# A change to a kernel

A Trainium2 kernel in Tile for eight cores. Each change is traced through the code before it is run; then its result is given, and at the end why.

## The inputs

From the reference program:

~~~python
D_MODEL = 1024
BATCH = 1
SEQ = 256
DEPTH = 2
N_MIXERS = 2
N_HEADS = 16
HEAD_DIM = D_MODEL // N_HEADS
D_ATTN = N_HEADS * HEAD_DIM
DILATED_GROUPS = ((128, 1), (512, 4), (2048, 16))
N_GROUPS = len(DILATED_GROUPS)
BLOCK = 128
D_FF = 7 * D_MODEL // 2
N_EXPERTS = 8
TOP_K = 2
RMS_EPS = 1e-6
kernel_name = 'hybrid_dilated_stickbreaking_moe'
_drawn_inputs = setup_float32
def setup_float32(seed: int = 0) -> dict:
    key = jax.random.key(0)
    ks = jax.random.split(key, 14)
    n_a = (DEPTH + 1) // 2
    n_b = DEPTH // 2
    def w(k, shape, fan_in):
        return jax.random.normal(k, shape, jnp.float32) * (fan_in ** -0.5)
    return {
        'x': jax.random.normal(ks[0], (BATCH, SEQ, D_MODEL), jnp.float32),
        'mix_norm': 1.0 + 0.02 * jax.random.normal(ks[1], (DEPTH, D_MODEL), jnp.float32),
        'ffn_norm': 1.0 + 0.02 * jax.random.normal(ks[2], (DEPTH, D_MODEL), jnp.float32),
        'dil_w_in': w(ks[3], (n_a, D_MODEL, N_GROUPS * 3 * D_ATTN), D_MODEL),
        'dil_w_out': w(ks[4], (n_a, D_ATTN, D_MODEL), D_ATTN),
        'sb_w_qkv': w(ks[5], (n_b, D_MODEL, 3 * D_ATTN), D_MODEL),
        'sb_w_out': w(ks[6], (n_b, D_ATTN, D_MODEL), D_ATTN),
        'ffn_w_gate_up': w(ks[7], (n_a, D_MODEL, 2 * D_FF), D_MODEL),
        'ffn_w_down': w(ks[8], (n_a, D_FF, D_MODEL), D_FF),
        'moe_w_router': w(ks[9], (n_b, D_MODEL, N_EXPERTS), D_MODEL),
        'moe_w_gate_up': w(ks[10], (n_b, N_EXPERTS, D_MODEL, 2 * D_FF), D_MODEL),
        'moe_w_down': w(ks[11], (n_b, N_EXPERTS, D_FF, D_MODEL), D_FF),
        'final_norm': 1.0 + 0.02 * jax.random.normal(ks[12], (D_MODEL,), jnp.float32),
    }
def setup_float32(seed=0):
    import zlib
    import numpy as np
    out = dict(_drawn_inputs(seed))
    spreads = {}
    factors = {}
    for name, (base, spread) in spreads.items():
        noise = np.random.default_rng([zlib.crc32(name.encode()), seed]).standard_normal(out[name].shape)
        drawn = base * np.exp(spread * noise) if base else spread * noise
        out[name] = __import__('jax').numpy.asarray(drawn.astype(out[name].dtype))
    for name, factor in factors.items():
        out[name] = (out[name] * factor).astype(out[name].dtype)
    return out
def setup_inputs():
    return {k: jnp.asarray(v).astype(jnp.bfloat16) for k, v in setup_float32(0).items()}
~~~

## The kernel

This version passes the check below.

~~~python
import numpy as np
import ml_dtypes
from concourse import mybir
import concourse.bass as bass
BF = mybir.dt.bfloat16
F32 = mybir.dt.float32
I32 = mybir.dt.int32
AF = mybir.ActivationFunctionType
OP = mybir.AluOpType
AX = mybir.AxisListType
ALL = [list(range(8))]
NEG = -1e30
EPS = 1e-6
def input_shard_spec():
    m = ("core_a", "core_b", "hbm")
    return {
        "moe_w_gate_up": (None, m, None, None),
        "moe_w_down": (None, m, None, None),
        "dil_w_out": (None, m, None),
        "sb_w_out": (None, m, None),
        "ffn_w_down": (None, m, None),
    }
def _consts():
    bf = ml_dtypes.bfloat16
    i = np.arange(128)
    ident = np.eye(128, dtype=np.float32)
    maskT = np.where(i[:, None] < i[None, :], 0.0, NEG).astype(np.float32)
    ntri = np.where(i[:, None] >= i[None, :], -1.0, 0.0).astype(np.float32)
    none_ = -np.ones((128, 128), np.float32)
    mean = np.full((128, 128), 1.0 / 1024, np.float32)
    ones = np.ones((128, 128), np.float32)
    sut = np.where(i[:, None] < i[None, :], 1.0, 0.0).astype(np.float32)
    cst = np.stack([ident, maskT, ntri, none_, mean, ones, sut], 1).astype(bf)
    sl = 2.0 ** (-8.0 * np.arange(1, 17) / 16)
    mb = np.zeros((8, 128, 2, 2, 3, 128), np.float32)
    for o in range(2):
        rel = o * 128 + i[:, None] - i[None, :]
        for g, dil in enumerate((1, 4, 16)):
            ok = (rel >= 0) & (rel % dil == 0)
            if g == 0:
                ok &= rel <= 128
            for hd in range(16):
                mb[hd // 2, :, hd % 2, o, g] = np.where(ok, -sl[hd] * rel, NEG)
    mb = mb.reshape(8 * 128, 2 * 2 * 384).astype(bf)
    onehot = np.zeros((8, 128, 8), np.float32)
    for e in range(8):
        onehot[e, :, e] = 1
    onehot = onehot.reshape(1024, 8)
    iota = np.broadcast_to(np.arange(256, dtype=np.float32), (128, 256)).copy()
    return cst, mb, onehot, iota
def kernel(tc, ins, outs):
    nc = tc.nc
    out = outs[0]
    V, S, T, G = nc.vector, nc.scalar, nc.tensor, nc.gpsimd
    ET = mybir.EngineType
    cst_np, mb_np, oh_np, iota_np = _consts()
    cst_d = nc.inline_tensor(cst_np)
    mb_d = nc.inline_tensor(mb_np)
    oh_d = nc.inline_tensor(oh_np)
    iota_d = nc.inline_tensor(iota_np)
    pid = nc.sync.partition_id()
    with tc.sbuf_pool(name="w", bufs=1) as W, tc.sbuf_pool(name="s", bufs=1) as P:
        x = ins["x"]
        class Region:
            def __init__(self, m, nm):
                self.t = W.tile([128, 4096], BF, name=f"{nm}{m}", tag=f"wg{m}")
                self.o = 0
            def cut(self, shape, dt=BF):
                n = int(np.prod(shape[1:])) * (2 if dt == F32 else 1)
                ap = self.t[0:shape[0], self.o:self.o + n]
                self.o += n
                assert self.o <= 4096
                if dt == F32:
                    ap = ap.bitcast(F32)
                if len(shape) == 3:
                    ap = ap.rearrange("p (a b) -> p a b", a=shape[1])
                if len(shape) == 4:
                    ap = ap.rearrange("p (a b c) -> p a b c", a=shape[1], b=shape[2])
                return ap
        Z7, Z8, Z9, Z10, Z11, Z12, Z13 = (Region(m, "z") for m in range(7, 14))
        xt = Z13.cut([128, 2, 1024])
        xn = Z13.cut([128, 2, 1024])
        hnT = Z12.cut([128, 8, 256])
        junk = Z12.cut([128, 1024])
        xo = Z12.cut([128, 1024])
        prs = [Z11.cut([128, 3, 384]) for _ in range(2)]
        mb = Z11.cut([128, 2, 2, 384])
        yT = Z11.cut([128, 256])
        pts = [Z10.cut([128, 3, 384]) for _ in range(2)]
        kT = Z10.cut([128, 3, 256])
        dgs = [Z10.cut([128, 2, 128]) for _ in range(2)]
        qA, qB = (Z9.cut([128, 3, 256]) for _ in range(2))
        vA, vB = (Z9.cut([128, 2, 3, 128]) for _ in range(2))
        kS, vS, yT2 = (Z9.cut([128, 256]) for _ in range(3))
        zms = [Z8.cut([128, 384], F32) for _ in range(2)]
        zxs, sps, ats = ([Z8.cut([128, 384]) for _ in range(2)] for _ in range(3))
        hid = Z7.cut([112, 4, 256])
        fsg = [Z7.cut([112, 256], F32) for _ in range(4)]
        idt = P.tile([128, 128], BF, name="idt")
        cst = P.tile([128, 6, 128], BF, name="cst")
        graw = P.tile([128, 128], BF, name="graw")
        oh = P.tile([128, 8], F32, name="oh")
        iota = P.tile([128, 256], F32, name="iota")
        wr16 = P.tile([128, 8, 8], BF, name="wr16")
        slab0 = W.tile([128, 7, 1024], BF, name="slab0", tag="sl0")
        slab1 = W.tile([128, 2, 8, 448], BF, name="slab1", tag="sl1")
        slab2 = W.tile([128, 7, 1024], BF, name="slab2", tag="sl2")
        slab3 = W.tile([128, 7, 1024], BF, name="slab3", tag="sl3")
        def win(g, q):
            c = q * 3 + g
            sl = slab0[:, c, :] if c < 7 else slab2[:, c - 7, :]
            return sl.rearrange("p (k c) -> p k c", k=8)
        wo = slab2[:, 2, :]
        fd = slab2[0:112, 3:7, :]
        fgu = slab1
        def sqkv(q):
            return slab3[:, q, :].rearrange("p (k c) -> p k c", k=8)
        so = slab3[:, 3, :]
        V.memset(xo[:], 0.0)
        V.memset(graw[:], 0.0)
        SYNC = mybir.DependencyInfo(mybir.DependencyClass.Sync, mybir.DependencyReason.DATA)
        def dma(**kw):
            return tc.keep_in_program_order(nc.sync.dma_start(**kw))
        def act_set(name):
            tc.keep_in_program_order(S.preload_act_table_set(name))
        LNEXP, SILU = "natural_log_exp_and_others", "silu_and_others"
        act_set(LNEXP)
        for b in range(2):
            dma(out=xt[:, b, :], in_=x[0, b * 128:(b + 1) * 128, :])
        dma(out=idt[:], in_=cst_d[:, 0, :])
        dma(out=graw[0:16, :], in_=ins["mix_norm"].rearrange("l (f p) -> (l f) p", p=128))
        dma(out=graw[16:32, :], in_=ins["ffn_norm"].rearrange("l (f p) -> (l f) p", p=128))
        dma(out=graw[32:40, :], in_=ins["final_norm"].rearrange("(f p) -> f p", p=128))
        w_in = ins["dil_w_in"]
        def load_win(g, q):
            dma(out=win(g, q), in_=w_in[0, :, bass.ds(pid * 128 + (g * 3072 + q * 1024), 128)].rearrange("(k p) c -> p k c", p=128))
        for g in range(3):
            for q in range(2):
                load_win(g, q)
        dma(out=mb[:], in_=mb_d[bass.ds(pid * 128, 128), :].rearrange("p (h o f) -> p h o f", h=2, o=2))
        for g in range(3):
            load_win(g, 2)
        dma(out=wo, in_=ins["dil_w_out"][0, :, :])
        dma(out=xo[0:32, :], in_=x[0, bass.ds(pid * 32, 32), :])
        dma(out=cst[:], in_=cst_d[:, 1:7, :])
        wgu = ins["ffn_w_gate_up"]
        for kh in range(2):
            for u in range(2):
                dma(out=fgu[:, u, kh * 4:(kh + 1) * 4, :],
                    in_=wgu[0, kh * 512:(kh + 1) * 512, bass.ds(pid * 448 + u * 3584, 448)].rearrange("(k p) c -> p k c", p=128))
        dma(out=fd, in_=ins["ffn_w_down"][0, :, :].rearrange("(j p) f -> p j f", p=112))
        wq, mw, md = ins["sb_w_qkv"], ins["moe_w_gate_up"], ins["moe_w_down"]
        stream = []
        for q in (1, 0, 2):
            stream.append((1.46, lambda q=q: dma(
                out=sqkv(q), in_=wq[0, :, bass.ds(pid * 128 + q * 1024, 128)].rearrange("(k p) c -> p k c", p=128))))
        stream.append((0.8, lambda: dma(out=so, in_=ins["sb_w_out"][0, :, :])))
        stream.append((0.5, lambda: [
            dma(out=oh[:], in_=oh_d[bass.ds(pid * 128, 128), :]),
            dma(out=iota[:], in_=iota_d[:, :]),
            dma(out=wr16[:], in_=ins["moe_w_router"][0, :, :].rearrange("(k p) e -> p k e", p=128))][0]))
        wg = {}
        def ld_wg(m, u, kh):
            if m not in wg:
                wg[m] = W.tile([128, 2, 8, 256], BF, name=f"wg{m}", tag=f"wg{m}")
            return dma(out=wg[m][:, u, kh * 4:(kh + 1) * 4, :],
                       in_=mw[0, 0, kh * 512:(kh + 1) * 512, u * 3584 + m * 256:u * 3584 + (m + 1) * 256].rearrange("(k p) c -> p k c", p=128))
        for m in range(14):
            for u in range(2):
                for kh in range(2):
                    stream.append((0.8, lambda m=m, u=u, kh=kh: ld_wg(m, u, kh)))
        wd = {}
        def ld_wd(m, kq):
            if m not in wd:
                wd[m] = W.tile([128, 28, 256], BF, name=f"wd{m}", tag=f"sl{m}")
            return dma(out=wd[m][:, kq * 7:(kq + 1) * 7, :],
                       in_=md[0, 0, kq * 896:(kq + 1) * 896, m * 256:(m + 1) * 256].rearrange("(k p) c -> p k c", p=128))
        for m in range(4):
            for kq in range(4):
                stream.append((1.4, lambda m=m, kq=kq: ld_wd(m, kq)))
        def pump(us, after=None):
            first = True
            while stream and us > 0:
                t, th = stream.pop(0)
                d = th()
                if first and after is not None:
                    tc.add_manual_dep(d.ins, after.ins.name, SYNC)
                first = False
                us -= t
        maskT, ntri, none_, mean, ones, sut = (cst[:, j, :] for j in range(6))
        ident = idt[:]
        hT = P.tile([128, 8, 32], F32, name="hT")
        gT = P.tile([128, 5, 8], F32, name="gT")
        ev = [P.tile([128, 8, 256], BF, name=f"ev{j}") for j in range(2)]
        rs = P.tile([128, 8, 256], BF, name="rs")
        part = P.tile([128, 8, 256], BF, name="part")
        hn16 = [P.tile([128, 256], BF, name=f"hn16_{j}") for j in range(2)]
        xtok = P.tile([32, 1024], BF, name="xtok")
        xall = ev[0][:].rearrange("p (b r) f -> p b (r f)", b=2)
        gate = P.tile([32, 8], F32, name="gate")
        gall = P.tile([128, 2, 8], F32, name="gall")
        yfin = xtok
        yall = ev[1][:].rearrange("p (b r) f -> p b (r f)", b=2)
        eps = P.tile([128, 1], F32, name="eps")
        G.memset(eps[:], EPS)
        G.memset(qA[64:128], 0.0)
        G.memset(qB[0:64], 0.0)
        G.memset(vA[:, :, :, 64:128], 0.0)
        G.memset(vB[:, :, :, 0:64], 0.0)
        sgs = [P.tile([128, 256], F32, name=f"msg{i}") for i in range(2)]
        for i in range(2):
            G.memset(sgs[i][:], 0.0)
        last = {}
        def rms_rstd(outt, ms):
            n = outt.shape[0]
            tmp = P.tile(list(outt.shape), F32, name="rtmp", tag="rtmp", bufs=2)
            last["ln"] = S.activation(tmp[:], ms, AF.Ln, bias=eps[0:n])
            last["rstd"] = S.activation(outt, tmp[:], AF.Exp, scale=-0.5)
        def add_res(r):
            V.tensor_tensor(out=hT[:].rearrange("p f t -> p (f t)"), in0=hT[:].rearrange("p f t -> p (f t)"), in1=r, op=OP.add)
        def owner_norm(ps_pool, gi, out16):
            sq = P.tile([128, 8, 32], BF, name=f"sq{gi}", tag="sq")
            V.tensor_tensor(out=sq[:], in0=hT[:], in1=hT[:], op=OP.mult)
            hg = P.tile([128, 8, 32], F32, name=f"hg{gi}", tag="hg")
            G.tensor_tensor(out=hg[:], in0=hT[:], in1=gT[:, gi, :].unsqueeze(2).to_broadcast([128, 8, 32]), op=OP.mult)
            ms = ps_pool.tile([128, 512], F32, name=f"ms{gi}", tag="mm")
            for f in range(8):
                T.matmul(ms[:, 0:32], mean, sq[:, f, :], start=(f == 0), stop=(f == 7))
            rstd = P.tile([128, 32], F32, name=f"rstd{gi}", tag="rstd")
            rms_rstd(rstd[:], ms[:, 0:32])
            V.tensor_tensor(out=out16.rearrange("p (f t) -> p f t", f=8), in0=hg[:],
                            in1=rstd[:].unsqueeze(1).to_broadcast([128, 8, 32]), op=OP.mult)
        def evac(i, o, inn):
            return V.tensor_copy(o, inn) if i % 2 == 0 else S.copy(o, inn)
        def put_part(ps_pool, lhs, rhs, nk, part_t):
            evs = []
            for j in range(4):
                ps = ps_pool.tile([128, 512], F32, name="po", tag="mm")
                for ff in range(2):
                    f = 2 * j + ff
                    for k in range(nk):
                        T.matmul(ps[:, ff * 256:(ff + 1) * 256], lhs(k, f), rhs(k), start=(k == 0), stop=(k == nk - 1))
                dst = part_t.rearrange("p s (f t) -> p f s t", f=8)[:, 2 * j:2 * j + 2]
                evs.append(evac(j, dst, ps[:].rearrange("p (f s t) -> p f s t", f=2, s=8)))
            return evs
        ss = P.tile([128, 2], F32, name="ss")
        rs0 = P.tile([128, 2], F32, name="rs0")
        for b in range(2):
            S.activation(junk[:], xt[:, b, :], AF.Square, scale=1.0 / 32, accum_out=ss[:, b:b + 1])
            rms_rstd(rs0[:, b:b + 1], ss[:, b:b + 1])
            V.tensor_scalar(out=xn[:, b, :], in0=xt[:, b, :], scalar1=rs0[:, b:b + 1], scalar2=None, op0=OP.mult)
        with tc.psum_pool(name="pt", bufs=1) as PT:
            gps = PT.tile([128, 128], BF, name="gps")
            T.transpose(gps[:], graw[:], ident)
            V.tensor_copy(gT[:], gps[:, 0:40].rearrange("p (a f) -> p a f", a=5))
            for f in range(8):
                tp = PT.tile([128, 256], BF, name="tp", tag="tp", bufs=4)
                for b in range(2):
                    T.transpose(tp[:, b * 128:(b + 1) * 128], xn[:, b, f * 128:(f + 1) * 128], ident)
                if f % 2 == 0:
                    V.tensor_scalar(out=hnT[:, f, :], in0=tp[:], scalar1=gT[:, 0, f:f + 1], scalar2=None, op0=OP.mult)
                else:
                    S.activation(hnT[:, f, :], tp[:], AF.Copy, scale=gT[:, 0, f:f + 1])
        shared = [rs[:]] + [e[:] for e in ev] + [gall[:]]
        with tc.collective(replica_groups=ALL, shared_outs=shared, sems=9) as cc:
            sems = list(cc.sems)
            def exchange_sum(j, pool):
                inc = cc.remote_dma_broadcast_einops(rs[:], part[:], remote_sem=sems[j], rearrange="R p S f -> S p R f")
                cc.wait_inc(sems[j], inc, acquire=[rs[:]])
                ps = pool.tile([128, 512], F32, name="rsum", tag="mm")
                for r in range(8):
                    T.matmul(ps[:, 0:256], ident, rs[:, r, :], start=(r == 0), stop=(r == 7))
                add_res(ps[:, 0:256])
            def all_gather(j, dst, src, pat, sizes=None):
                inc = cc.remote_dma_broadcast_einops(dst, src, remote_sem=sems[j], repeat=pat, sizes=sizes)
                cc.wait_inc(sems[j], inc, acquire=[dst])
            with tc.psum_pool(name="pa", bufs=1) as PA:
                for g in range(3):
                    for q in range(2):
                        ps = PA.tile([128, 512], F32, name="qk", tag="mm", bufs=2)
                        for k in range(8):
                            T.matmul(ps[:, 0:256], win(g, q)[:, k, :], hnT[:, k, :], start=(k == 0), stop=(k == 7))
                        if q == 0:
                            V.tensor_scalar(out=qA[0:64, g, :], in0=ps[0:64, 0:256], scalar1=0.125, scalar2=None, op0=OP.mult)
                            S.activation(qB[64:128, g, :], ps[64:128, 0:256], AF.Copy, scale=0.125)
                        else:
                            evac(g, kT[:, g, :], ps[:, 0:256])
                sc = []
                for h in range(2):
                    qh = (qA, qB)[h]
                    s_ = PA.tile([128, 3, 512], F32, name="sc", tag="sc", bufs=2)
                    for bank, (o, qb, kb) in enumerate(((0, 0, 0), (1, 1, 0), (0, 1, 1))):
                        T.matmul(s_[:, bank, 0:384], ident, mb[:, h, o, :], start=True, stop=False)
                        for g in range(3):
                            T.matmul(s_[:, bank, g * 128:(g + 1) * 128], qh[:, g, qb * 128:(qb + 1) * 128],
                                     kT[:, g, kb * 128:(kb + 1) * 128], start=False, stop=(g == 2))
                    sc.append(s_)
                for b in range(2):
                    ps = PA.tile([128, 512], F32, name="vps", tag="mm", bufs=2)
                    for g in range(3):
                        for k in range(8):
                            T.matmul(ps[:, g * 128:(g + 1) * 128], hnT[:, k, b * 128:(b + 1) * 128], win(g, 2)[:, k, :],
                                     start=(k == 0), stop=(k == 7))
                    pv = ps[:, 0:384].rearrange("p (g c) -> p g c", g=3)
                    V.tensor_copy(vA[:, b, :, 0:64], pv[:, :, 0:64])
                    S.copy(vB[:, b, :, 64:128], pv[:, :, 64:128])
                for h in range(2):
                    s_ = sc[h]
                    nmx = P.tile([128, 2], F32, name=f"nmx{h}")
                    z = P.tile([128, 2], F32, name=f"z{h}")
                    rz = P.tile([128, 2], F32, name=f"rz{h}")
                    pr, dg = prs[h], dgs[h]
                    for j, bk in enumerate((slice(0, 1), slice(1, 3))):
                        V.tensor_reduce(out=nmx[:, j:j + 1], in_=s_[:, bk, 0:384], axis=AX.XY, op=OP.max, negate=True)
                        S.activation(pr[:, bk, :], s_[:, bk, 0:384], AF.Exp, bias=nmx[:, j:j + 1], accum_out=z[:, j:j + 1])
                        V.reciprocal(rz[:, j:j + 1], z[:, j:j + 1])
                        V.tensor_scalar(out=dg[:, j, :], in0=ident, scalar1=rz[:, j:j + 1], scalar2=None, op0=OP.mult)
                    tp = PA.tile([128, 3, 512], F32, name="ptp", tag="sc", bufs=2)
                    pt = pts[h]
                    for g in range(3):
                        for bank in range(3):
                            T.matmul(tp[:, g, bank * 128:(bank + 1) * 128], pr[:, bank, g * 128:(g + 1) * 128],
                                     dg[:, min(bank, 1), :], start=True, stop=True)
                        evac(g + h, pt[:, g, :], tp[:, g, 0:384])
                yps = PA.tile([128, 512], F32, name="yps", tag="mm", bufs=2)
                for h in range(2):
                    vh = (vA, vB)[h]
                    for g in range(3):
                        T.matmul(yps[:, 0:256], vh[:, 0, g, :], pts[h][:, g, 0:256], start=(h == 0 and g == 0), stop=False)
                        T.matmul(yps[:, 128:256], vh[:, 1, g, :], pts[h][:, g, 256:384], start=False, stop=(h == 1 and g == 2))
                V.tensor_copy(yT[:], yps[:, 0:256])
            with tc.psum_pool(name="pb", bufs=4) as PB:
                e = put_part(PB, lambda k, f: wo[:, f * 128:(f + 1) * 128], lambda k: yT[:], 1, part[:])
                for f in range(8):
                    tp = PB.tile([128, 256], BF, name="tpo", tag="zt", bufs=4)
                    T.transpose(tp[:, 0:128], xo[:, f * 128:(f + 1) * 128], ident)
                    V.tensor_copy(hT[:, f, :], tp[:, 0:32])
                pump(2.5, e[0])
                exchange_sum(0, PB)
                owner_norm(PB, 2, hn16[0][:])
                act_set(SILU)
                pump(7, last["rstd"])
                all_gather(4, ev[0][:], hn16[0][:], "R p f -> S p R f")
                rhs0 = ev[0][:].rearrange("p r (f t) -> p f r t", f=8)
                for j in range(4):
                    gu = PB.tile([112, 2, 256], F32, name="gu", tag="mm")
                    for u in range(2):
                        for k in range(8):
                            T.matmul(gu[:, u, :], fgu[:, u, k, j * 112:(j + 1) * 112], rhs0[:, k], start=(k == 0), stop=(k == 7))
                    sg = fsg[j]
                    S.activation(sg[:], gu[:, 0, :], AF.Silu)
                    V.tensor_tensor(out=hid[:, j, :], in0=sg[:], in1=gu[:, 1, :], op=OP.mult)
                e = put_part(PB, lambda k, f: fd[:, k, f * 128:(f + 1) * 128], lambda k: hid[:, k, :], 4, part[:])
                pump(2.5, e[1])
                act_set(LNEXP)
                exchange_sum(1, PB)
                owner_norm(PB, 1, hn16[1][:])
                pump(7, last["rstd"])
                all_gather(5, ev[1][:], hn16[1][:], "R p f -> S p R f")
                rhs1 = ev[1][:].rearrange("p r (f t) -> p f r t", f=8)
                for q in (1, 0):
                    ps = PB.tile([128, 512], F32, name="qk2", tag="mm")
                    for k in range(8):
                        T.matmul(ps[:, 0:256], sqkv(q)[:, k, :], rhs1[:, k], start=(k == 0), stop=(k == 7))
                    if q == 0:
                        V.tensor_scalar(out=qA[0:64, 0, :], in0=ps[0:64, 0:256], scalar1=0.125, scalar2=None, op0=OP.mult)
                        S.activation(qB[64:128, 0, :], ps[64:128, 0:256], AF.Copy, scale=0.125)
                    else:
                        V.tensor_copy(kS[:], ps[:, 0:256])
                zts, lts = [], []
                for rep in range(2):
                    for h in range(2):
                        qh = (qA, qB)[h][:, 0, :]
                        zt = PB.tile([128, 512], F32, name="zt", tag="zt", bufs=4)
                        T.matmul(zt[:, 0:256], kS[:, 0:128], qh, start=True, stop=False)
                        T.matmul(zt[:, 256:384], kS[:, 128:256], qh[:, 128:256], start=False, stop=False)
                        T.matmul(zt[:, 0:128], ident, maskT, start=False, stop=False)
                        T.matmul(zt[:, 256:384], ident, maskT, start=False, stop=(rep == 0))
                        (zts, lts)[rep].append(zt)
                for h in range(2):
                    zm, zx, sp = zms[h], zxs[h], sps[h]
                    V.tensor_scalar(out=zm[:], in0=zts[h][:, 0:384], scalar1=60.0, scalar2=None, op0=OP.min)
                    V.tensor_scalar(out=zx[:], in0=zts[h][:, 0:384], scalar1=60.0, scalar2=60.0, op0=OP.max, op1=OP.subtract)
                    S.activation(zm[:], zm[:], AF.Exp)
                    S.activation(sp[:], zm[:], AF.Ln, bias=1.0)
                    for w_ in (zx, sp):
                        T.matmul(lts[h][:, 0:256], ntri, w_[:, 0:256], start=False, stop=False)
                        T.matmul(lts[h][:, 128:256], none_, w_[:, 256:384], start=False, stop=False)
                        T.matmul(lts[h][:, 256:384], ntri, w_[:, 256:384], start=False, stop=(w_ is sp))
                ps = PB.tile([128, 512], F32, name="vps2", tag="mm")
                for k in range(8):
                    T.matmul(ps[:, 0:256], sqkv(2)[:, k, :], rhs1[:, k], start=(k == 0), stop=(k == 7))
                V.tensor_copy(vS[:], ps[:, 0:256])
                vtp = PB.tile([128, 2, 128], BF, name="vtp", tag="mm")
                for b in range(2):
                    T.transpose(vtp[:, b, :], vS[:, b * 128:(b + 1) * 128], ident)
                V.tensor_copy(vA[:, :, 0, 0:64], vtp[:, :, 0:64])
                V.tensor_copy(vB[:, :, 0, 64:128], vtp[:, :, 64:128])
                yps = PB.tile([128, 512], F32, name="yps2", tag="mm")
                for h in range(2):
                    at = ats[h]
                    S.activation(at[:], lts[h][:, 0:384], AF.Exp)
                    vh = (vA, vB)[h]
                    T.matmul(yps[:, 0:256], vh[:, 0, 0, :], at[:, 0:256], start=(h == 0), stop=False)
                    T.matmul(yps[:, 128:256], vh[:, 1, 0, :], at[:, 256:384], start=False, stop=(h == 1))
                V.tensor_copy(yT2[:], yps[:, 0:256])
                e = put_part(PB, lambda k, f: so[:, f * 128:(f + 1) * 128], lambda k: yT2[:], 1, part[:])
                pump(2.5, e[0])
                exchange_sum(2, PB)
                wr = P.tile([128, 8, 8], F32, name="wr")
                V.tensor_copy(wr[:], wr16[:])
                sq = P.tile([128, 8, 32], BF, name="sqr", tag="sq")
                V.tensor_tensor(out=sq[:], in0=hT[:], in1=hT[:], op=OP.mult)
                hg = P.tile([128, 8, 32], F32, name="hgr", tag="hg")
                V.tensor_tensor(out=hg[:], in0=hT[:], in1=gT[:, 3, :].unsqueeze(2).to_broadcast([128, 8, 32]), op=OP.mult)
                hg16 = P.tile([128, 8, 32], BF, name="hg16", tag="hg16")
                V.tensor_copy(hg16[:], hg[:])
                ms = PB.tile([128, 512], F32, name="msr", tag="mm")
                for f in range(8):
                    T.matmul(ms[0:32, 0:1], sq[:, f, :], mean[:, 0:1], start=(f == 0), stop=(f == 7))
                lg = PB.tile([128, 512], F32, name="lg", tag="mm")
                for f in range(8):
                    T.matmul(lg[0:32, 0:8], hg[:, f, :], wr[:, f, :], start=(f == 0), stop=(f == 7))
                rstd = P.tile([32, 1], F32, name="rstdr")
                rms_rstd(rstd[:], ms[0:32, 0:1])
                for j in range(2):
                    tp = PB.tile([32, 512], BF, name="xtp", tag="mm")
                    for i in range(4):
                        T.transpose(tp[:, i * 128:(i + 1) * 128], hg16[:, j * 4 + i, :], ident)
                    V.tensor_scalar(out=xtok[:, j * 512:(j + 1) * 512], in0=tp[:], scalar1=rstd[:], scalar2=None, op0=OP.mult)
                all_gather(6, xall[:], xtok[:], "R (b t) f -> S (R t) b f", {"b": 2, "t": 16})
                lgs = P.tile([32, 8], F32, name="lgs")
                V.tensor_scalar(out=lgs[:], in0=lg[0:32, 0:8], scalar1=rstd[:], scalar2=None, op0=OP.mult)
                top = P.tile([32, 8], F32, name="top")
                V.max(out=top[:], in_=lgs[:])
                tw = P.tile([32, 2], F32, name="tw")
                td = P.tile([32, 1], F32, name="td")
                V.tensor_tensor(out=td[:], in0=top[:, 0:1], in1=top[:, 1:2], op=OP.subtract)
                te = P.tile([32, 1], F32, name="te")
                r_ = S.activation(te[:], td[:], AF.Exp, scale=-1.0)
                pump(1000, r_)
                te1 = P.tile([32, 1], F32, name="te1")
                V.tensor_scalar(out=te1[:], in0=te[:], scalar1=1.0, scalar2=None, op0=OP.add)
                tr = P.tile([32, 1], F32, name="tr")
                V.reciprocal(tr[:], te1[:])
                V.tensor_tensor(out=tw[:, 1:2], in0=te[:], in1=tr[:], op=OP.mult)
                V.tensor_tensor(out=tw[:, 0:1], in0=tr[:], in1=tw[:, 1:2], op=OP.subtract)
                g2 = P.tile([32, 8], F32, name="g2")
                V.tensor_scalar(out=g2[:], in0=lgs[:], scalar1=top[:, 1:2], scalar2=tw[:, 1:2], op0=OP.is_ge, op1=OP.mult)
                g1 = P.tile([32, 8], F32, name="g1")
                V.tensor_scalar(out=g1[:], in0=lgs[:], scalar1=top[:, 0:1], scalar2=tw[:, 0:1], op0=OP.is_ge, op1=OP.mult)
                V.tensor_tensor(out=gate[:], in0=g1[:], in1=g2[:], op=OP.add)
                act_set(SILU)
                all_gather(7, gall[:], gate[:], "R (b t) e -> S (R t) b e", {"b": 2, "t": 16})
            with tc.psum_pool(name="pm", bufs=2) as PB:
                gus = [PB.tile([128, 2, 256], F32, name=f"mgu{i}", bufs=1) for i in range(4)]
                for i in range(4):
                    V.memset(gus[i][:, 1, :], 0.0)
                ge8 = P.tile([128, 2, 8], F32, name="ge8")
                V.tensor_tensor(out=ge8[:], in0=gall[:], in1=oh[:].unsqueeze(1).to_broadcast([128, 2, 8]), op=OP.mult)
                ge = P.tile([128, 2], F32, name="ge")
                V.tensor_reduce(out=ge[:], in_=ge8[:], axis=AX.X, op=OP.add)
                sel = P.tile([128, 2], F32, name="sel")
                V.tensor_scalar(out=sel[:], in0=ge[:], scalar1=0.0, scalar2=None, op0=OP.is_gt)
                sel16 = P.tile([128, 2], BF, name="sel16")
                V.tensor_scalar(out=sel16[:], in0=ge[:], scalar1=0.0, scalar2=None, op0=OP.is_gt)
                pps = PB.tile([128, 512], F32, name="pps", tag="mm")
                T.matmul(pps[:, 2:3], ones, sel16[:, 0:1], start=True, stop=False)
                T.matmul(pps[:, 2:3], ones, sel16[:, 1:2], start=False, stop=False)
                T.matmul(pps[:, 0:2], sut, sel16[:], start=False, stop=False)
                T.matmul(pps[:, 1:2], ones, sel16[:, 0:1], start=False, stop=True)
                ci = P.tile([1, 4], I32, name="ci")
                V.tensor_scalar(out=ci[:, 0:1], in0=pps[0:1, 2:3], scalar1=1.0, scalar2=None, op0=OP.max)
                pos = P.tile([128, 2], F32, name="pos")
                V.tensor_copy(pos[:], pps[:, 0:2])
                big = P.tile([1, 1], F32, name="big")
                V.tensor_scalar(out=big[:], in0=pps[0:1, 2:3], scalar1=128.0, scalar2=None, op0=OP.is_gt)
                V.tensor_scalar(out=ci[:, 1:2], in0=big[:], scalar1=255.0, scalar2=1.0, op0=OP.mult, op1=OP.add)
                V.tensor_scalar(out=ci[:, 2:3], in0=big[:], scalar1=127.0, scalar2=1.0, op0=OP.mult, op1=OP.add)
                engs = {ET.PE: T, ET.Activation: S, ET.DVE: V}
                why = "the token count and the two extents derived from it are computed in 1..256"
                nN = nc.values_load(ci[0:1, 0:1], engines=tuple(engs), min_val=1, max_val=256, skip_runtime_bounds_check_because=why)
                rN, rF = {}, {}
                for en, eng in engs.items():
                    rN[en] = eng.shape_register(0)
                    eng.move_shape([rN[en]], [[(1, nN)]])
                def dyn(ap, en, r=None):
                    return ap.shape_from_register((r or rN)[en])
                C = 256
                Sel = P.tile([128, 2, C], BF, name="Sel")
                SelG = P.tile([128, 2, C], BF, name="SelG")
                for b in range(2):
                    V.tensor_scalar(out=Sel[:, b, :], in0=iota[:], scalar1=pos[:, b:b + 1], scalar2=sel[:, b:b + 1], op0=OP.is_equal, op1=OP.mult)
                xe = ev[1]
                for f in range(8):
                    ps = PB.tile([128, 512], F32, name="xps", tag="mm")
                    for b in range(2):
                        T.matmul(dyn(ps[:, 0:C], ET.PE), xall[:, b, f * 128:(f + 1) * 128], dyn(Sel[:, b, :], ET.PE), start=(b == 0), stop=(b == 1))
                    if f % 2 == 0:
                        V.tensor_copy(dyn(xe[:, f, :], ET.DVE), dyn(ps[:, 0:C], ET.DVE))
                    else:
                        S.activation(dyn(xe[:, f, :], ET.Activation), dyn(ps[:, 0:C], ET.Activation), AF.Copy)
                for b in range(2):
                    V.tensor_scalar(out=SelG[:, b, :], in0=iota[:], scalar1=pos[:, b:b + 1], scalar2=ge[:, b:b + 1], op0=OP.is_equal, op1=OP.mult)
                SelT = P.tile([128, 2, 256], BF, name="SelT")
                hd = [ev[0][:, j, :] for j in range(8)]
                for j in range(28):
                    if j == 8:
                        Y2 = Region(2, "y")
                        hd += [Y2.cut([128, 256]) for _ in range(16)]
                        Y3 = Region(3, "y")
                        hd += [Y3.cut([128, 256]) for _ in range(4)]
                        Y0 = Region(0, "y")
                        yT8 = Y0.cut([128, 8, 256])
                        ye = Y0.cut([128, 2, 1024])
                        G.memset(yT8, 0.0)
                        G.memset(ye[:, 1, :], 0.0)
                    if j == 4:
                        for cb in range(2):
                            tp = PB.tile([128, 512], BF, name="stp", tag="zt", bufs=2)
                            for b in range(2):
                                T.transpose(tp[:, b * 128:(b + 1) * 128], SelG[:, b, cb * 128:(cb + 1) * 128], ident)
                            V.tensor_copy(SelT[:, cb, :], tp[:, 0:256])
                        nT = nc.values_load(ci[0:1, 1:2], engines=(ET.PE,), min_val=1, max_val=256, skip_runtime_bounds_check_because=why)
                        nF = nc.values_load(ci[0:1, 2:3], engines=(ET.PE, ET.Activation), min_val=1, max_val=128, skip_runtime_bounds_check_because=why)
                        for en in (ET.PE, ET.Activation):
                            rF[en] = engs[en].shape_register(1)
                            engs[en].move_shape([rF[en]], [[(1, nF)]])
                        rT = T.shape_register(2)
                        T.move_shape([rT], [[(1, nT)]])
                    wt = wg[j // 2]
                    gu = gus[j % 4]
                    for u in range(2):
                        for k in range(8):
                            T.matmul(dyn(gu[:, u, :], ET.PE), wt[:, u, k, (j % 2) * 128:(j % 2 + 1) * 128], dyn(xe[:, k, :], ET.PE), start=(k == 0), stop=(k == 7))
                    sg = sgs[j % 2]
                    S.activation(dyn(sg[:], ET.Activation), dyn(gu[:, 0, :], ET.Activation), AF.Silu)
                    V.tensor_tensor(out=hd[j], in0=sg[:], in1=gu[:, 1, :], op=OP.mult)
                dst_all = part[:].rearrange("p s (f t) -> p f s t", f=8)
                for f in range(8):
                    ps = PB.tile([128, 512], F32, name="yd", tag="mm")
                    for k in range(28):
                        T.matmul(dyn(ps[:, 0:256], ET.PE), wd[f // 2][:, k, (f % 2) * 128:(f % 2 + 1) * 128], dyn(hd[k], ET.PE), start=(k == 0), stop=(k == 27))
                    V.tensor_copy(dyn(yT8[:, f, :], ET.DVE), dyn(ps[:, 0:256], ET.DVE))
                    fs = slice(f * 128, (f + 1) * 128)
                    tp = PB.tile([128, 2, 256], F32, name="ytp", tag="zt", bufs=2)
                    T.matmul(tp[:, 0, 0:128], yT8[:, f, 0:128], ident, start=True, stop=True)
                    S.copy(ye[:, 0, fs], tp[:, 0, 0:128])
                    T.matmul(dyn(tp[:, 1, 0:128], ET.PE, rF), yT8[:, f, 128:256], dyn(ident, ET.PE, rF), start=True, stop=True)
                    S.activation(dyn(ye[:, 1, fs], ET.Activation, rF), dyn(tp[:, 1, 0:128], ET.Activation, rF), AF.Copy)
                    ps = PB.tile([128, 512], F32, name="sc2", tag="zt", bufs=2)
                    T.matmul(ps[:, 0:256], ye[:, 0, fs], SelT[:, 0, :], start=True, stop=False)
                    T.matmul(ps[:, 0:256].shape_from_register(rT), ye[:, 1, fs], SelT[:, 1, :].shape_from_register(rT), start=False, stop=True)
                    evac(f, dst_all[:, f].rearrange("p s (b t) -> p s b t", b=2), ps[:, 0:256].rearrange("p (b s t) -> p s b t", b=2, s=8))
                act_set(LNEXP)
                exchange_sum(3, PB)
                sqf = P.tile([128, 8, 32], BF, name="sqf", tag="sq")
                V.tensor_tensor(out=sqf[:], in0=hT[:], in1=hT[:], op=OP.mult)
                hgf = P.tile([128, 8, 32], BF, name="hgf", tag="hg16")
                V.tensor_tensor(out=hgf[:], in0=hT[:], in1=gT[:, 4, :].unsqueeze(2).to_broadcast([128, 8, 32]), op=OP.mult)
                ms = PB.tile([128, 512], F32, name="msf", tag="mm")
                for f in range(8):
                    T.matmul(ms[0:32, 0:1], sqf[:, f, :], mean[:, 0:1], start=(f == 0), stop=(f == 7))
                rstf = P.tile([32, 1], F32, name="rstf")
                rms_rstd(rstf[:], ms[0:32, 0:1])
                for j in range(2):
                    tp = PB.tile([32, 512], BF, name="ftp", tag="mm")
                    for i in range(4):
                        T.transpose(tp[:, i * 128:(i + 1) * 128], hgf[:, j * 4 + i, :], ident)
                    V.tensor_scalar(out=yfin[:, j * 512:(j + 1) * 512], in0=tp[:], scalar1=rstf[:], scalar2=None, op0=OP.mult)
                all_gather(8, yall[:], yfin[:], "R (b t) f -> S (R t) b f", {"b": 2, "t": 16})
        ov = out[0, :, :].rearrange("(r b t) f -> b r t f", r=8, b=2)
        for b in range(2):
            nc.sync.dma_start(out=ov[b], in_=yall[:, b, :])
~~~

## The check

Each version is built for the chip and then run in the instruction-level simulator with its race detector on. The run must end, and the outputs must be finite and agree with the reference within bounds. A version can fail by a data race, a semaphore race, a deadlock, NaN or inf, wrong values, a read of memory that it has not written, or a refusal by the build. The simulator fills memory that was never written with NaN and refuses most reads of bytes that still belong to an earlier tile. Tile gives a tile its slot at its first write; tiles of one tag take their slots in the order in which the code first writes them, while other ready work may be reordered; a deadlock over slots is found when the kernel is built.

## Change 1, to the kernel above

~~~diff
--- before.py
+++ after.py
@@ -335,11 +335,11 @@
                     tp = PB.tile([128, 256], BF, name="tpo", tag="zt", bufs=4)
                     T.transpose(tp[:, 0:128], xo[:, f * 128:(f + 1) * 128], ident)
                     V.tensor_copy(hT[:, f, :], tp[:, 0:32])
-                pump(2.5, e[0])
+                pump(4.4, e[3])
                 exchange_sum(0, PB)
                 owner_norm(PB, 2, hn16[0][:])
                 act_set(SILU)
-                pump(7, last["rstd"])
+                pump(15, last["rstd"])
                 all_gather(4, ev[0][:], hn16[0][:], "R p f -> S p R f")
                 rhs0 = ev[0][:].rearrange("p r (f t) -> p f r t", f=8)
                 for j in range(4):
@@ -351,11 +351,11 @@
                     S.activation(sg[:], gu[:, 0, :], AF.Silu)
                     V.tensor_tensor(out=hid[:, j, :], in0=sg[:], in1=gu[:, 1, :], op=OP.mult)
                 e = put_part(PB, lambda k, f: fd[:, k, f * 128:(f + 1) * 128], lambda k: hid[:, k, :], 4, part[:])
-                pump(2.5, e[1])
+                pump(4.4, e[3])
                 act_set(LNEXP)
                 exchange_sum(1, PB)
                 owner_norm(PB, 1, hn16[1][:])
-                pump(7, last["rstd"])
+                pump(10.5, last["rstd"])
                 all_gather(5, ev[1][:], hn16[1][:], "R p f -> S p R f")
                 rhs1 = ev[1][:].rearrange("p r (f t) -> p f r t", f=8)
                 for q in (1, 0):
@@ -405,7 +405,7 @@
                     T.matmul(yps[:, 128:256], vh[:, 1, 0, :], at[:, 256:384], start=False, stop=(h == 1))
                 V.tensor_copy(yT2[:], yps[:, 0:256])
                 e = put_part(PB, lambda k, f: so[:, f * 128:(f + 1) * 128], lambda k: yT2[:], 1, part[:])
-                pump(2.5, e[0])
+                pump(5.0, e[3])
                 exchange_sum(2, PB)
                 wr = P.tile([128, 8, 8], F32, name="wr")
                 V.tensor_copy(wr[:], wr16[:])
@@ -438,7 +438,7 @@
                 V.tensor_tensor(out=td[:], in0=top[:, 0:1], in1=top[:, 1:2], op=OP.subtract)
                 te = P.tile([32, 1], F32, name="te")
                 r_ = S.activation(te[:], td[:], AF.Exp, scale=-1.0)
-                pump(1000, r_)
+                pump(0.8, r_)
                 te1 = P.tile([32, 1], F32, name="te1")
                 V.tensor_scalar(out=te1[:], in0=te[:], scalar1=1.0, scalar2=None, op0=OP.add)
                 tr = P.tile([32, 1], F32, name="tr")
@@ -449,7 +449,7 @@
                 V.tensor_scalar(out=g2[:], in0=lgs[:], scalar1=top[:, 1:2], scalar2=tw[:, 1:2], op0=OP.is_ge, op1=OP.mult)
                 g1 = P.tile([32, 8], F32, name="g1")
                 V.tensor_scalar(out=g1[:], in0=lgs[:], scalar1=top[:, 0:1], scalar2=tw[:, 0:1], op0=OP.is_ge, op1=OP.mult)
-                V.tensor_tensor(out=gate[:], in0=g1[:], in1=g2[:], op=OP.add)
+                pump(1000, V.tensor_tensor(out=gate[:], in0=g1[:], in1=g2[:], op=OP.add))
                 act_set(SILU)
                 all_gather(7, gall[:], gate[:], "R (b t) e -> S (R t) b e", {"b": 2, "t": 16})
             with tc.psum_pool(name="pm", bufs=2) as PB:
~~~

### Trace

1. The hunks in order.
 - Hunk 1a: `pump(2.5, e[0])` becomes `pump(4.4, e[3])`. It touches slab3 (`sqkv`, `so`).
 - Hunk 1b: `pump(7, ...)` becomes `pump(15, last["rstd"])`. It touches `oh`, `iota`, `wr16` and the first `wg{m}` tags.
 - Hunk 2a: `pump(2.5, e[1])` becomes `pump(4.4, e[3])`, with more `wg{m}` tiles.
 - Hunk 2b: `pump(7, ...)` becomes `pump(10.5, ...)`, with more `wg{m}` tiles.
 - Hunk 3: `pump(2.5, e[0])` becomes `pump(5.0, e[3])`.
 - Hunk 4: `pump(1000, r_)` becomes `pump(0.8, r_)`.
 - Hunk 5: the add into `gate` becomes the anchor of a new `pump(1000, ...)`.
 No shape, PSUM tag or collective semaphore changes. What moves is the code position at which prefetch DMAs are traced.

2. The stream contents. Three `sqkv` loads cost 1.46 each, `so` costs 0.8, and the bundle of `oh`, `iota` and `wr16` costs 0.5. Next come 56 `ld_wg` items of 0.8, four per m, so item n (from 0) belongs to m = n // 4. Last come 16 `ld_wd` items of 1.4. The loop is `while stream and us > 0`, so a pump takes one more item whenever a positive remainder is left.

3. The old counts.
 - `pump(2.5)`: 2.5, 1.04, then -0.42; 2 items (q=1, q=0).
 - `pump(7)`: 1.46, 0.8 and 0.5 leave 4.24, then 6 wg items.
 - `pump(2.5)`: 4 wg items, total 10.
 - `pump(7)`: 9, total 19.
 - `pump(2.5)` after the second attention: 4, total 23.
 Before the stick-breaking attention the passing code had reached item 18, that is m=4. After `exchange_sum(2)` everything else is pumped.

4. The new counts.
 - `pump(4.4)`: three times 1.46 leave 0.02, still positive, so `so` goes too; 4 items.
 - `pump(15)`: the bundle leaves 14.5; 18 wg items leave 0.1, so a 19th goes. Items 0..18, m 0..4.
 - `pump(4.4)`: 5 items leave 0.4, so 6 go. Items 19..24, up to m=6.
 - `pump(10.5)`: 13 items leave 0.1, so 14 go. Items 25..38.
 Item 28 opens m=7, item 32 opens m=8, and item 36 opens m=9. Thus by `all_gather(5, ...)` the code has traced first writes of `wg7`, `wg8` and `wg9`. The remainders of 0.1 are far above float rounding, and m=8 would be reached with six items fewer.

5. Who else holds these tags? `Region.__init__` makes `W.tile([128, 4096], BF, ..., tag=f"wg{m}")`, and `Z7, ..., Z13` are regions for m = 7..13. Pool `W` has `bufs=1`, so each tag has one slot. `ld_wg` makes `W.tile([128, 2, 8, 256], ..., tag=f"wg{m}")`, which shares that slot. For m = 7, 8 and 9 the order between the region and the weight tile now matters.

6. Tag wg7. Z7 holds `hid` and `fsg`. Their first writes are the `S.activation(sg[:], ...)` and `hid[:, j, :]` writes of the FFN, before `pump(10.5)` in code order. Their last read is the `put_part` with `lambda k: hid[:, k, :]`, also earlier. So wg7 waits for a release that does not depend on wg7. This tag closes on that `put_part` line.

7. Tag wg8. Z8 holds `zms`, `zxs`, `sps` and `ats`. Is any of these written before `pump(10.5)`? The memsets of the setup name `xo`, `graw`, `eps`, `qA`, `qB`, `vA`, `vB` and `sgs`; none is in Z8. The dilated attention writes `prs`, `dgs`, `pts` and `yT`, in Z10 and Z11. The first write into Z8 is `V.tensor_scalar(out=zm[:], in0=zts[h][:, 0:384], ...)`, after `rhs1` and the q/k projections, hence after `pump(10.5)`.
 A slot is given at first write, and tiles of one tag take it in code order. The earlier `Region(...)` call reserves nothing. So `wg8` takes the slot first and Z8 must wait for its release.

8. When is `wg8` released? After all its accessors. Its readers are the matmuls of the expert loop with `wt = wg[j // 2]`, j = 16 and 17. They take `xe[:, k, :]`, made from `xall` and `Sel`. `xall` comes from `all_gather(6, xall[:], xtok[:], ...)`, and `xtok` from `hT` after `exchange_sum(2, PB)`. That exchange sends `part`, written by `put_part` from `yT2`, which comes from `at` in `ats`, a cut of Z8.
 So Z8's first write waits for wg8's release, the release waits for matmul j=17, and that matmul waits for data computed through Z8. The cycle does not depend on any schedule: every edge is a slot edge in code order or a data edge.

9. Could the scheduler let Z8 go first? Other ready work may be reordered, but first writes within one tag follow code order, and the wg8 DMAs are themselves held in program order by `tc.keep_in_program_order`. That path is shut.

10. Tag wg9. Z9 holds `qA`, `qB`, `vA`, `vB`, `kS`, `vS` and `yT2`. Its first write is `G.memset(qA[64:128], 0.0)`, ahead of all pumps. So Z9 owns the slot, and wg9 waits for the last read, `lambda k: yT2[:]` in the third `put_part`. This alone holds back the sync queue after item 35. Which engine issues the collective's transfers is not printed; whether they would stand behind it is left open. The fault in step 8 does not need it.

11. The later pumps. `pump(5.0)` takes 7 items: 39..45, m 9..11. Z10 and Z11 are last read in the dilated attention and its `put_part`, earlier in code. `pump(0.8)` takes exactly one item (0.8 - 0.8 = 0), item 46. `pump(1000, ...)` then traces the rest, including `wd0..3` on tags sl0..sl3; their slab readers (`win`, `wo`, `fd`, `fgu`, `sqkv`, `so`) all stand earlier. `wg12` and `wg13` follow Z12 and Z13, whose last reads are at the `xo` transposes or before.

12. The new anchors. `e[3]` is the `S.copy` return of `evac(3, ...)`, the same kind as the old `e[1]`. The `gate` add is on VectorE, and `after.ins.name` is read as for the VectorE return `e[0]`. The bundle holding `oh`, `iota` and `wr16` is still pumped before `V.tensor_copy(wr[:], wr16[:])`. `sqkv` and `so` are loaded before their matmuls. No operand rule is newly touched.

13. Weighing. The certain fault is the inverted order on tag wg8: the weight tile is traced ahead of region Z8's first write, with one slot and a data path from Z8 to the reader of `wg8`. It is met when slots are assigned at the build, ahead of any value or race in the simulator. The forecast is a deadlock over slots.

Verdict before the run: it deadlocks (chance of passing: 4 in 100).

### Result

The version deadlocked.

~~~text
concourse.bass_interp.DeadlockException: Deadlock detected!
Tile y0_1191 (needed by I-1192, InstMemset from kernel.py::516) is waiting for a slot of tag 'wg0' of pool 'w' (bufs=1); all of that tag's slots are held by wg0_515.
Tile wg9_709 (needed by I-710, InstDMACopy from kernel.py::123) is waiting for a slot of tag 'wg9' (without tag= or offset=, a tile's tag is its name) of pool 'w' (bufs=1); all of that tag's slots are held by z9_108.
Tile z8_107 (needed by I-756, InstTensorScalarPtr from kernel.py::382) is waiting for a slot of tag 'wg8' of pool 'w' (bufs=1); all of that tag's slots are held by wg8_704.
If the tiles on a line above must be live at the same time, raise bufs= for their tag or give some of them another tag.
Core 0, ins I-711, InstDMACopy from kernel.py::123 deadlocked waiting for instruction I-710, InstDMACopy from kernel.py::123 to start in instruction I-711
Core 0, ins I-712, InstDMACopy from kernel.py::123 deadlocked waiting for instruction I-711, InstDMACopy from kernel.py::123 to start in instruction I-712
Core 0, ins I-757, InstTensorScalarPtr from kernel.py::383 deadlocked waiting for instruction I-756, InstTensorScalarPtr from kernel.py::382 to start in instruction I-757
Core 0, ins I-758, InstActivation from kernel.py::384 deadlocked waiting for instruction I-756, InstTensorScalarPtr from kernel.py::382 to complete in instruction I-758
Core 0, ins I-759, InstActivation from kernel.py::385 deadlocked waiting for instruction I-758, InstActivation from kernel.py::384 to complete in instruction I-759
Core 0, ins I-760, InstMatmult from kernel.py::387 deadlocked waiting for instruction I-757, InstTensorScalarPtr from kernel.py::383 to complete in instruction I-760
Core 0, ins I-761, InstMatmult from kernel.py::388 deadlocked waiting for instruction I-757, InstTensorScalarPtr from kernel.py::383 to complete in instruction I-761
[cut]
~~~

## Trying a fix

Steps 7 and 8 found it: `z8_107`, needed by I-756, waits on tag `wg8` held by `wg8_704`. Step 10 explains I-710's wait on `z9_108`. The repair must end `pump(10.5, last["rstd"])` at item 31, the last of m=7; other anchors stay.

~~~diff
--- before.py
+++ after.py
@@ -356,5 +356,5 @@
                 exchange_sum(1, PB)
                 owner_norm(PB, 1, hn16[1][:])
-                pump(10.5, last["rstd"])
+                pump(5.5, last["rstd"])
                 all_gather(5, ev[1][:], hn16[1][:], "R p f -> S p R f")
                 rhs1 = ev[1][:].rearrange("p r (f t) -> p f r t", f=8)
~~~

After 25 wg items, 5.5 takes seven more: six leave 0.7. Items 25..31 stop at m=7, whose region is already read out. Then `pump(5.0)` takes 32..38, opening `wg8` and `wg9` after the last uses of Z8 and Z9 in code; `pump(0.8)` takes 39, and the rest follow the gate add. The remaining risk is an ordering or race that the deadlock hid, most likely at the later anchors; it seems small. Chance of passing: 91 in 100.

The patched version passed the check.

The pass confirms that stopping this pump after item 31 removes the deadlock; the patched version was not run on a chip. The patch cures the fault for the check and gives up the early tracing of items 32..38, still ahead of the original's item 18. "must end" at item 31 is too strong: an earlier end, or other regions in the `Z8.cut` lines, could serve too. No run tested the other hunks alone.

## Why change 1 failed

Within a tag of one slot, tiles take it at their first write, in code order, and `Region(...)` reserves nothing. This rule is stated under "The check". Before the change the second `pump(7, last["rstd"])` stopped at item 18 (m = 4), and the weight tile of m = 8 was first traced in `pump(1000, r_)`, after the last read of `ats`. That distance alone protected the Z8 lines.

On a chip. The build stops while the instructions are being ordered, so no program exists and nothing reaches a chip.

The trace in hindsight. The forecast was right, by the right cause; steps 4, 7 and 8 decided it. Step 10 also holds: the wait for Z9 appeared as it said. In the patched version that wait can end, since `wg8` and `wg9` are first written after the third `put_part` in the code. Step 10 left open which engine issues the collective's transfers; neither run settles it, and the verdict did not need it.

To carry over. When a prefetch moves earlier in a Tile kernel, recount which item each pump reaches. For each `bufs=1` tag opened sooner, check which tile of that tag is first written earlier in the code. The last use of that tile must wait neither for the other tile's data nor for anything held in order behind the other tile's first write.
